# A change to a kernel

A Trainium2 kernel in raw Bass. Each change is traced through the code before it is run; then its result is given, and at the end why.

## The inputs

From the reference program:

~~~python
D_MODEL = 1024
BATCH = 1
SEQ = 1024
DEPTH = 2
GRID_W = 64
CTX_LEN = 256
CONV_W = 256
FOUR_GROUPS = 4
FOUR_GROUP_DIM = 64
FOUR_W = FOUR_GROUPS * FOUR_GROUP_DIM
N_HEADS = 8
N_KV = 2
GROUP = N_HEADS // N_KV
HEAD_DIM = 64
ATT_W = N_HEADS * HEAD_DIM
KV_W = N_KV * HEAD_DIM
MIX_W = CONV_W + FOUR_W + ATT_W
Q_START = 3 * CONV_W + FOUR_W
K_START = Q_START + ATT_W
V_START = K_START + KV_W
PROJ_W = V_START + KV_W
AXIS_DIM = HEAD_DIM // 2
ROPE_THETA = 10000.0
Q_BLOCK = 128
D_FF = 4 * D_MODEL
N_MOD = 6
EPS = 1e-6
kernel_name = "hybrid_conv_fourier_gqa_dit_block"
_drawn_inputs = setup_inputs
def setup_inputs(seed: int = 0) -> dict:
    key = jax.random.key(seed)
    ks = jax.random.split(key, 20)
    f32 = jnp.float32
    D = D_MODEL
    nrm = lambda k, shp, s: jax.random.normal(k, shp, f32) * s
    return {
        "x": nrm(ks[0], (BATCH, SEQ, D), 1.0),
        "c": nrm(ks[1], (BATCH, D), 1.0),
        "ctx": nrm(ks[2], (BATCH, CTX_LEN, D), 1.0),
        "c_ctx": nrm(ks[3], (D,), 1.0),
        "w_ada": nrm(ks[4], (DEPTH, D, N_MOD * D), D ** -0.5),
        "b_ada": nrm(ks[5], (DEPTH, N_MOD * D), 0.01),
        "w_in": nrm(ks[6], (DEPTH, D, PROJ_W), D ** -0.5),
        "conv_w": nrm(ks[7], (DEPTH, 3, CONV_W), 3 ** -0.5),
        "q_gain": 1.0 + nrm(ks[8], (DEPTH, HEAD_DIM), 0.02),
        "k_gain": 1.0 + nrm(ks[9], (DEPTH, HEAD_DIM), 0.02),
        "w_out": nrm(ks[10], (DEPTH, MIX_W, D), MIX_W ** -0.5),
        "g_pre_mix": 1.0 + nrm(ks[11], (DEPTH, D), 0.02),
        "g_post_mix": 1.0 + nrm(ks[12], (DEPTH, D), 0.02),
        "g_pre_ffn": 1.0 + nrm(ks[13], (DEPTH, D), 0.02),
        "g_post_ffn": 1.0 + nrm(ks[14], (DEPTH, D), 0.02),
        "w_ffn_up": nrm(ks[15], (DEPTH, D, D_FF), D ** -0.5),
        "w_ffn_down": nrm(ks[16], (DEPTH, D_FF, D), D_FF ** -0.5),
    }
def setup_inputs(seed=0):
    import zlib
    import numpy as np
    out = dict(_drawn_inputs(seed))
    spreads = {}
    factors = {'ctx': 5.126,
     'b_ada': 2.731,
     'q_gain': 8.0,
     'k_gain': 8.0,
     'g_pre_mix': 2.96,
     'g_post_mix': 4.04,
     'g_pre_ffn': 4.285,
     'g_post_ffn': 4.328}
    for name, (base, spread) in spreads.items():
        noise = np.random.default_rng([zlib.crc32(name.encode()), seed]).standard_normal(out[name].shape)
        drawn = base * np.exp(spread * noise) if base else spread * noise
        out[name] = __import__('jax').numpy.asarray(drawn.astype(out[name].dtype))
    for name, factor in factors.items():
        out[name] = (out[name] * factor).astype(out[name].dtype)
    return out
~~~

## The kernel

This version passes the check below. Parts that the changes do not touch are left out, as marked.

~~~python
from contextlib import ExitStack
import numpy as np
import concourse.bass as bass
from concourse import mybir
F32 = mybir.dt.float32
F32R = mybir.dt.float32r
ALU = mybir.AluOpType
ACT = mybir.ActivationFunctionType
AXX = mybir.AxisListType.X
P = 128
D = 1024
SEQ = 1024
CTX = 256
DEPTH = 2
GRID_W = 64
NK = D // P
HEADS, KV, HD = 8, 2, 64
GROUP = HEADS // KV
FF = 4 * D
BLOCK_FF = 512
BLOCKS = FF // BLOCK_FF
# ... lines 22 to 26 left out
ADA_UNITS = N_MOD * D // P
# ... lines 28 to 47 left out
        self.width = min(tokens, 512)
        self.blocks = tokens // self.width
        self.tiles = self.width // P
        self.key0 = 0 if stream else CTX
        self.keys = CTX if stream else CTX + SEQ
        self.kinds = IN_KINDS if full else [IN_KINDS[0], IN_KINDS[-1]]
# ... lines 54 to 63 left out
        self.sem, self.total, self.at = sem, 0, {}
    def plan(self, key):
        self.total += 1
        self.at[key] = self.total
# ... lines 68 to 75 left out
def backbone(nc, xT, ctxT, cols, rope, dft, weights, ada, out, scratch_x, scratch_c):
# ... lines 77 to 79 left out
    def at(name, shape, dt, kb):
        return nc.alloc_sbuf_tensor_at(name, shape, dt, offset=int(base + kb * KB))
    ctx = ExitStack()
    with ctx:
# ... lines 84 to 92 left out
        prob = at("prob", [P, 2, CTX + SEQ], F32, 32)
        pt_hi = at("pt_hi", [P, 10, 256], F32R, 42)
        pt_lo = at("pt_lo", [P, 10, 256], F32R, 52)
        o_raw = at("o_raw", [P, 2, 256], F32, 62)
        q_st = at("q_st", [P, HEADS, SEQ], F32R, 64)
        x_sb = at("x_sb", [P, NK, SEQ], F32, 64)
        x_ctx = at("x_ctx", [P, NK, CTX], F32, 64)
        k_hi = at("k_hi", [P, KV, CTX + SEQ], F32R, 96)
        k_lo = at("k_lo", [P, KV, CTX + SEQ], F32R, 106)
        v_st = at("v_st", [P, 10, KV, 2 * HD], F32R, 116)
# ... lines 103 to 121 left out
        q_inv = at("q_inv", [P, 8, HD], F32, 156 + 1 / 32)
        f4 = at("f4", [P, 8, 256], F32, 156 + 1 / 32)
        o_nat = at("o_nat", [P, 4, 512], F32, 160 + 1 / 32)
# ... lines 125 to 130 stand in the diff
        w_hi = at("w_hi", [P, SPLIT_SLOTS, UNIT], F32R, 188 + 1 / 32)
        w_lo = at("w_lo", [P, SPLIT_SLOTS, UNIT], F32R, 196 + 1 / 32)
# ... lines 133 to 138 left out
        row_max = at("row_max", [P, 4], F32, small + 1)
        row_sum = at("row_sum", [P, 4, 4], F32, small + 1 + 1 / 32)
        row_inv = at("row_inv", [P, 4], F32, small + 1 + 3 / 32)
        banks = ctx.enter_context(nc.psum_tensor("banks", [P, 8, 512], F32))
        bank = [banks[:, i, :] for i in range(8)]
        scores = banks[:, 0:5, :].rearrange("p b n -> p (b n)")
        def column(name, i=0, n=1):
            return col[:, COLUMNS[name][0] + i:COLUMNS[name][0] + i + n]
        ident = column("ident", 0, P)
# ... lines 148 to 153 left out
        hi_done, lo_done = sem("w_hi_done"), sem("w_lo_done")
        silu_done, ada_used, mod_done = sem("silu_done"), sem("ada_used"), sem("mod_done")
        act_chain, dve_chain = sem("act_chain"), sem("dve_chain")
# ... lines 157 to 163 stand in the diff
        nt_ready = signal("nt_ready")
        xh_ready = signal("xh_ready")
# ... lines 166 to 189 left out
        four_lo_done = signal("four_lo_done")
        s_done = signal("s_done")
        max_done = signal("max_done")
        exp_done = signal("exp_done")
        pt_done = signal("pt_done")
        ph_done = signal("ph_done")
        pl_done = signal("pl_done")
        o_done = signal("o_done")
        o_copied = signal("o_copied")
        fold_done = signal("fold_done")
        o_nat_done = signal("o_nat_done")
# ... lines 201 to 203 left out
        out_done = signal("out_done")
        y_done = signal("y_done")
# ... lines 206 to 210 left out
        acc_done = signal("acc_done")
        STAGES = ("pre", "post", "pre2", "post2")
# ... lines 213 to 218 stand in the diff
        def score_at(p, i):
            return (i % 2) * max(p.keys, 512)
        def score_parts(p, i):
            at0, out = score_at(p, i), []
            a = 0
            while a < p.keys:
                col0 = (at0 + a) % 512
                z = min(a + 512 - col0, p.keys)
                out.append((a, z, (at0 + a) // 512, col0))
                a = z
            if len(out) > 1 and i % 2 == 0:
                out = out[-1:] + out[:-1]
            return out
        def turns(p):
            return [(a, min(a + 4, p.keys // P)) for a in range(0, p.keys // P, 4)]
        def turn_bank(p, t, b):
            return bank[5 + (t * len(turns(p)) + b) % 2]
        def turn_before(p, t, b):
            return divmod(t * len(turns(p)) + b - 2, len(turns(p))) if t * len(turns(p)) + b >= 2 else None
        for p in passes:
# ... lines 239 to 248 stand in the diff
                            s.plan((n, ph, rb, c))
            for g, (j, rb) in enumerate(p.groups):
                kind, c = p.kinds[j]
                in_done.plan((n, g))
                if kind in ("k", "q", "u", "f"):
                    in_drained.plan((n, g))
# ... lines 255 to 317 left out
        for rb in range(2):
            total = 0
            for p in passes:
                for ph in ("pre", "post") if p.full else ("pre",):
# ... lines 322 to 327 stand in the diff
            return bank[(1 if ph == "post2" else 5) - rb]
        def is_qk(p, g):
            return 0 <= g < len(p.groups) and p.kinds[p.groups[g][0]][0] in ("k", "q")
        def cut(p, rb):
            return slice(rb * p.width, (rb + 1) * p.width)
        def x_of(p):
            return x_ctx if p.stream else x_sb
# ... lines 335 to 340 left out
        def y_of(p):
            return y_ctx if p.stream else y_lat
# ... lines 343 to 395 left out
        def _(act):
            chain = Chain()
            def split(u, used=None, key=None, extra=0, loop=None):
# ... lines 399 to 401 left out
                act.wait_ge(s_raw[u % RAW_SLOTS], loads if loop is None else loop * (16 * FFN_UNITS // RAW_SLOTS) + loads)
                act.activation(w_hi[:, u % SPLIT_SLOTS, :], raw[:, u % RAW_SLOTS, :], ACT.Copy)\
                    .then_inc(hi_done, 1)
            def load_x(p, source):
                for rb in range(p.blocks):
                    act.dma_start(x_of(p)[:, :, cut(p, rb)],
                                  source[:, cut(p, rb)].rearrange("(c p) t -> p c t", p=P)).then_inc(s_x[rb], 16)
            def source_of(p):
# ... lines 410 to 423 stand in the diff
                    for c in range(NK):
                        if ph == "pre" and c == 0:
# ... lines 426 to 432 stand in the diff
                        act.wait_ge(nt_ready.sem, nt_ready[p.n, ph, rb, c])
                        act.activation(xn_hi[:, c, cut(p, rb)], norm_t[:, c % 2, 0:p.width], ACT.Identity,
                                            bias=mods(p, shift, c)).then_inc(xh_ready.sem, 1)
            act.wait_ge(s_cols, 16)
            act.activation(silu[:, 0, :], column("cond", 0, 2 * NK), ACT.Exp, scale=-1.0).then_inc(silu_done, 1)
            split(0)
            for p in passes:
                n = p.n
                u0 = p.unit0
# ... lines 442 to 518 left out
                for r in range(parts):
                    act.wait_ge(spec_done.sem, spec_done[n, r])
                    act.activation(
                        spec[:, :, :, r:p.tokens:parts].rearrange("p f c t -> p (f c) t"),
                        bank[r % 4][:, :].rearrange("p (f c t) -> p (f c) t", f=2, c=2), ACT.Copy).then_inc(spec_copied.sem, 1)
                k = 0
                for fc in range(2):
                    for rb in range(p.blocks):
                        act.wait_ge(four_done.sem, four_done[n, fc, rb])
                        act.activation(four_hi[:, fc, cut(p, rb)], bank[4 + k % 2][:, 0:p.width], ACT.Copy,
                                            scale=float(SEQ // p.tokens) ** 0.5).then_inc(four_hi_done.sem, 1)
# ... lines 530 to 561 stand in the diff
                            act.activation(o_raw[:, m % 2, :], bank[7][:, 0:256], ACT.Copy).then_inc(o_copied.sem, 1)
                    for t in range(p.tiles):
                        act.wait_ge(ot_done.sem, ot_done[n, rb, t])
                        lo = rb * p.width + t * P
# ... lines 566 to 581 stand in the diff
                f0 = u0 + len(p.kinds) + NK
                groups = 4 * p.blocks
                def mlp(b, i, last):
                    ex = 0 if i is None else i
                    u = f0 + b * FFN_UNITS
                    for j in range(4):
                        if j:
# ... lines 589 to 593 left out
                        for rb in range(p.blocks):
                            k = j * p.blocks + rb
                            act.wait_ge(up_done.sem, up_done[n, b, j, rb] + ex * groups)
                            if k >= 2:
                                jj, rr = divmod(k - 2, p.blocks)
                                act.wait_ge(hl_done.sem, hl_done[n, b, jj, rr] + ex * groups)
                            elif b:
                                jj, rr = divmod(groups - 2 + k, p.blocks)
                                act.wait_ge(hl_done.sem, hl_done[n, b - 1, jj, rr] + ex * groups)
                            act.activation(relu[:, k % 2, 0:p.width], bank[k % 4][:, 0:p.width], ACT.Relu).then_inc(relu_done.sem, 1)
                            act.wait_ge(relu_done.sem, relu_done[n, b, j, rb] + ex * groups)
                            act.activation(h_hi[:, j, cut(p, rb)], relu[:, k % 2, 0:p.width], ACT.Square).then_inc(hh_done.sem, 1)
                    for j in range(4):
                        if u + 5 + j >= all_units and last:
                            break
                        split(u + 5 + j, down_done if j else up_done, (n, b, j - 1, p.blocks - 1, 1) if j else (n, b, 3, p.blocks - 1), ex * (2 * groups if j else groups), i)
                mlp(0, None, False)
                with act.Fori(0, BLOCKS - 2) as i:
                    mlp(1, i, False)
# ... lines 613 to 621 stand in the diff
                    act.dma_start(dest[:, cut(p, rb)].rearrange("(c p) t -> p c t", p=P),
                                  x_of(p)[:, :, cut(p, rb)]).then_inc(s_saved, 16)
        @block.vector
        def _(dve):
# ... lines 626 to 631 stand in the diff
            def prenorm(p, ph):
                gain, shift = NORM_MOD[ph]
                def low(rb, c):
                    dve.wait_ge(xh_ready.sem, xh_ready[p.n, ph, rb, c])
# ... lines 636 to 641 stand in the diff
                    for c in range(NK):
                        if c >= 2:
                            dve.wait_ge(xl_ready.sem, xl_ready[p.n, ph, rb, c - 2])
                        dve.scalar_tensor_tensor(norm_t[:, c % 2, 0:p.width], x_of(p)[:, c, cut(p, rb)],
                                                      mods(p, gain, c), row_bank(ph, rb)[:, 0:p.width],
                                                      ALU.mult, ALU.mult).then_inc(nt_ready.sem, 1)
# ... lines 648 to 692 left out
            for p in passes:
# ... lines 694 to 820 left out
                else:
                    dve.tensor_tensor(g_st[:, 0, :], f4[:, 0, :], f4[:, 1, :], ALU.add).then_inc(dve_chain, 1)
# ... lines 823 to 825 left out
                for fc in range(2):
                    for rb in range(p.blocks):
                        dve.wait_ge(four_hi_done.sem, four_hi_done[n, fc, rb])
                        dve.scalar_tensor_tensor(four_lo[:, fc, cut(p, rb)], bank[4 + k % 2][:, 0:W],
                                                      float(SEQ // p.tokens) ** 0.5,
                                                      four_hi[:, fc, cut(p, rb)].bitcast(F32),
                                                      ALU.mult, ALU.subtract).then_inc(four_lo_done.sem, 1)
                        k += 1
# ... lines 834 to 847 stand in the diff
                                dve.tensor_tensor(
# ... lines 849 to 854 stand in the diff
                                              AXX, ALU.add).then_inc(dve_chain, 1)
# ... lines 856 to 875 stand in the diff
                y = y_of(p)
                def mlp(b, i):
                    ex = 0 if i is None else i
                    for j in range(4):
                        for rb in range(p.blocks):
                            k = j * p.blocks + rb
                            dve.wait_ge(relu_done.sem, relu_done[n, b, j, rb] + ex * groups)
                            if k >= 2 or b:
                                bb, kk = (b, k - 2) if k >= 2 else (b - 1, groups - 2 + k)
                                dve.wait_ge(hl_done.sem, hl_done[(n, bb) + divmod(kk, p.blocks)] + ex * groups)
# ... lines 886 to 894 left out
                            dve.tensor_tensor(h_lo[:, j, cut(p, rb)], act2[:, k % 2, 0:W],
                                                   h_hi[:, j, cut(p, rb)].bitcast(F32), ALU.subtract).then_inc(hl_done.sem, 1)
                    for j in range(4):
                        for rb in range(p.blocks):
                            for half in range(2):
                                k = (j * p.blocks + rb) * 2 + half
                                dve.wait_ge(down_done.sem, down_done[n, b, j, rb, half] + ex * 2 * groups)
                                yc = y[:, 2 * j + half, cut(p, rb)]
                                ps = bank[4 + k % 4][:, 0:W]
                                if b == 0:
                                    dve.tensor_copy(yc, ps).then_inc(acc_done.sem, 1)
# ... lines 906 to 911 stand in the diff
                    chain.extra = i * groups
                    mlp(1, i)
                chain.extra = 0
# ... lines 915 to 920 stand in the diff
            def split_matmuls(out_ap, pairs):
                last = len(pairs) - 1
                for k, ((s_hi, s_lo), (m_hi, m_lo)) in enumerate(pairs):
                    pe.matmul(out_ap, s_hi, m_hi, start=(k == 0), stop=False)
                    pe.matmul(out_ap, s_hi, m_lo, start=False, stop=False)
                    ins = pe.matmul(out_ap, s_lo, m_hi, start=False, stop=(k == last))
                return ins
# ... lines 928 to 940 stand in the diff
                    ins = pe.matmul(row_bank(ph, rb)[:, t * P:(t + 1) * P], stat_r[:, rb, t:t + 1].to_broadcast([P, P]),
# ... lines 942 to 957 stand in the diff
                pe.wait_ge(s_ada[k], 16 * (u // ADA_SLOTS + 1))
                for i in range(NK):
                    ins = pe.matmul(bank[l][:, 2 * (u % ADA_UNITS):2 * (u % ADA_UNITS) + 2],
                                    ada_w[:, k, i * P:(i + 1) * P], silu[:, 1, 2 * i:2 * i + 2],
                                    start=(i == 0), stop=(i == NK - 1))
                ins.then_inc(ada_used, 1)
            for u in range(DEPTH * ADA_UNITS):
                modulation(u // ADA_UNITS, u, u % ADA_SLOTS, None)
            for p in passes:
                n, W, u0 = p.n, p.width, p.unit0
                norm(p, "pre")
                G = len(p.groups)
# ... lines 970 to 1035 left out
                for fc in range(2):
                    for rb in range(p.blocks):
                        if k >= 2:
                            pe.wait_ge(four_lo_done.sem, four_lo_done[(n,) + divmod(k - 2, p.blocks)])
                        for comp in range(2):
                            ins = pe.matmul(bank[4 + k % 2][:, 0:W],
                                            table[:, (N_TABLES * 2 + comp) * P:(N_TABLES * 2 + comp + 1) * P],
                                            spec[:, fc, comp, cut(p, rb)], start=(comp == 0), stop=(comp == 1))
                        ins.then_inc(four_done.sem, 1)
                        k += 1
# ... lines 1046 to 1102 stand in the diff
                            pe.wait_ge(otl_done.sem, otl_done[n, rb, t - 2])
                        for c in range(4):
                            ins = pe.transpose(bank[t % 2][:, c * P:(c + 1) * P], o_nat[:, t, c * P:(c + 1) * P], ident)
                        ins.then_inc(ot_done.sem, 1)
                    for t in range(max(0, p.tiles - 2), p.tiles):
                        pe.wait_ge(otl_done.sem, otl_done[n, rb, t])
                def mixed(i, rb):
                    for lo_k, (hi, lo) in ((4, (att_hi, att_lo)), (2, (four_hi, four_lo)), (0, (conv_hi, conv_lo))):
# ... lines 1111 to 1127 stand in the diff
                groups = 4 * p.blocks
                def mlp(b, i):
                    ex = 0 if i is None else i
                    u = f0 + b * FFN_UNITS
                    for j in range(4):
                        for rb in range(p.blocks):
                            k = j * p.blocks + rb
                            if rb == 0:
                                pe.wait_ge(lo_done, ex * FFN_UNITS + (u + j + 1))
# ... lines 1137 to 1178 left out
        at = N_TABLES * 256 + i * P
# ... lines 1180 to 1229 left out
    parts = {"ident": np.eye(P, dtype=np.float32), "rot": rot, "fold": fold, "headones": heads,
             "ones": np.ones((P, 1), np.float32), "eps": np.full((P, 1), EPS, np.float32),
             "eps_q": np.full((P, 1), HD * EPS, np.float32), "cond": cond,
             "gain": np.ascontiguousarray(gains.T), "conv": by_partition(a["conv_w"]),
             "norm": by_partition(norms), "b_ada": by_partition(a["b_ada"])}
# ... lines 1235 to 1249 left out
~~~

## The check

Each version is built for the chip and then run in the instruction-level simulator with its race detector on. The run must end, and the outputs must be finite and agree with the reference within bounds. A version can fail by a data race, a semaphore race, a deadlock, NaN or inf, wrong values, a read of memory that it has not written, or a refusal by the build. The simulator fills memory that was never written with NaN and refuses most reads of bytes that still belong to an earlier tile. The race detector takes semaphore waits and drains, with what follows from them, as order. Queue order serves between TensorE's matmuls and transposes, except in the row-tile case below; on another engine it does not order a compute instruction's write after an earlier compute instruction's read, whatever the distance. It also counts as data races, when nothing orders them, two engines on one PSUM bank and 32-partition quadrant, reads included; two matmuls from different row tiles of one tiling mode into one bank and quadrant; and two Pool instructions in which different Q7 cores both read or both write the same 16 partitions, the cores being counted from each operand's start partition. A wait on an engine's compute instruction covers its earlier compute instructions. Most reads of SBUF or PSUM bytes last written under another tensor's name are refused, padding included.

## Change 1, to the kernel above

~~~diff
--- before.py
+++ after.py
@@ -125,6 +125,7 @@
         relu = at("relu", [P, 2, 512], F32, 160 + 1 / 32)
         act2 = at("act2", [P, 2, 512], F32, 164 + 1 / 32)
         norm_t = at("norm_t", [P, 2, 512], F32, 168 + 1 / 32)
+        sq_sum = at("sq_sum", [P, 2, 512], F32, 160 + 1 / 32)
         nsq = at("nsq", [P, 2, 512], F32, 164 + 1 / 32)
         cs = at("cs", [P, 2, SEQ], F32, 164 + 1 / 32)
         raw = at("raw", [P, RAW_SLOTS, UNIT], F32, 172 + 1 / 32)
@@ -157,7 +158,8 @@
         def signal(name):
             return Signal(sem(name))
         sq_ready = signal("sq_ready")
-        stat_used = signal("stat_used")
+        sq_added = signal("sq_added")
+        stat_done = signal("stat_done")
         rs_ready = signal("rs_ready")
         ri_ready = signal("ri_ready")
         rbc_ready = signal("rbc_ready")
@@ -213,6 +215,8 @@
         def stat_order(p, ph):
             if ph == "post":
                 return [(rb, c) for c in range(NK) for rb in range(p.blocks)]
+            if ph == "post2":
+                return [(rb, c + half) for c in range(0, NK, 2) for rb in range(p.blocks) for half in range(2)]
             return [(rb, c) for rb in range(p.blocks) for c in range(NK)]
         def att_steps(p):
             return [(h, t) for h in range(HEADS) for t in range(p.tiles)]
@@ -239,10 +243,11 @@
             n = p.n
             for ph in STAGES if p.full else STAGES[:1]:
                 for rb, c in stat_order(p, ph):
-                    for s in (sq_ready, stat_used):
-                        s.plan((n, ph, rb, c))
-                for rb in range(p.blocks):
-                    for s in (rs_ready, ri_ready, rbc_ready):
+                    sq_ready.plan((n, ph, rb, c))
+                    if c:
+                        sq_added.plan((n, ph, rb, c))
+                for rb in range(p.blocks):
+                    for s in (stat_done, rs_ready, ri_ready, rbc_ready):
                         s.plan((n, ph, rb))
                     for c in range(NK):
                         for s in (nt_ready, xh_ready, xl_ready) if ph.startswith("pre") else (x_new,):
@@ -322,6 +327,10 @@
                     if rb < p.blocks:
                         total += 16
                         x_loads[p.n, ph, rb] = total
+        def added_order(p, ph):
+            return [(rb, c) for rb, c in stat_order(p, ph) if c]
+        def turn_of(p, ph, rb, c):
+            return added_order(p, ph).index((rb, c))
         def stat_bank(ph, rb):
             return bank[(3 if ph == "post2" else 7) - rb]
         def row_bank(ph, rb):
@@ -410,14 +419,18 @@
                 if p.layer == 0:
                     return ctxT if p.stream else xT
                 return scratch_c if p.stream else scratch_x
-            def squares(p, ph, rb, c, k, src):
+            def squares(p, ph, rb, c, src):
+                if c == 0:
+                    act.activation(sq_sum[:, rb, 0:p.width], src, ACT.Square).then_inc(sq_ready.sem, 1)
+                    return
+                k = turn_of(p, ph, rb, c)
                 if k >= 2:
-                    act.wait_ge(stat_used.sem, stat_used[(p.n, ph) + stat_order(p, ph)[k - 2]])
+                    act.wait_ge(sq_added.sem, sq_added[(p.n, ph) + added_order(p, ph)[k - 2]])
                 act.activation(nsq[:, k % 2, 0:p.width], src, ACT.Square).then_inc(sq_ready.sem, 1)
             def roots(p, ph, rb):
-                act.wait_ge(stat_used.sem, stat_used[p.n, ph, rb, NK - 1])
+                act.wait_ge(stat_done.sem, stat_done[p.n, ph, rb])
                 act.activation(stat_s[:, rb, 0:p.tiles], stat_bank(ph, rb)[:, 0:p.tiles],
-                                    ACT.Sqrt, bias=column("eps"), scale=1.0 / D).then_inc(rs_ready.sem, 1)
+                               ACT.Sqrt, bias=column("eps"), scale=1.0 / D).then_inc(rs_ready.sem, 1)
             def prenorm(p, ph):
                 shift = NORM_MOD[ph][1]
                 for rb in range(p.blocks):
@@ -426,7 +439,8 @@
                             act.wait_ge(s_x[rb], x_loads[p.n, ph, rb])
                         if ph == "pre2":
                             act.wait_ge(x_new.sem, x_new[p.n, "post", rb, c])
-                        squares(p, ph, rb, c, rb * NK + c, x_of(p)[:, c, cut(p, rb)])
+                        squares(p, ph, rb, c, x_of(p)[:, c, cut(p, rb)])
+                for rb in range(p.blocks):
                     roots(p, ph, rb)
                 for rb in range(p.blocks):
                     for c in range(NK):
@@ -530,32 +544,42 @@
                         k += 1
                 N = len(att_steps(p))
                 for rb in range(p.blocks):
-                    for i in range(N + 2):
-                        t = i - 1
-                        def high(b):
-                            k0, k1 = turns(p)[b]
-                            act.wait_ge(pt_done.sem, pt_done[n, rb, t, b])
-                            if t >= 2:
-                                act.wait_ge(o_done.sem, o_done[n, rb, t // 2 - 1, b])
-                            act.activation(pt_hi[:, k0:k1, (t % 2) * P:(t % 2 + 1) * P],
-                                           turn_bank(p, t, b)[:, 0:(k1 - k0) * P].rearrange("p (k q) -> p k q", q=P),
-                                           ACT.Copy).then_inc(ph_done.sem, 1)
-                        if 0 <= t < N:
-                            for b in range(len(turns(p)))[:2]:
-                                high(b)
-                        if i < N:
-                            act.wait_ge(max_done.sem, max_done[n, rb, i])
-                            if i >= 2:
-                                act.wait_ge(pt_done.sem, pt_done[n, rb, i - 2, len(turns(p)) - 1])
-                            for b, (a, z, bk, col0) in enumerate(score_parts(p, i)):
-                                act.activation(prob[:, i % 2, a:z], bank[bk][:, col0:col0 + z - a], ACT.Exp,
-                                               bias=row_max[:, i % 4:i % 4 + 1],
-                                               accum_out=row_sum[:, i % 4, b:b + 1]).then_inc(exp_done.sem, 1)
-                        if 0 <= t < N:
-                            for b in range(len(turns(p)))[2:]:
-                                high(b)
-                        if i % 2 and i >= 3:
-                            m = (i - 3) // 2
+                    def exps(i, events):
+                        parts = score_parts(p, i)
+                        for b in events:
+                            if b >= len(parts):
+                                continue
+                            if b == 0:
+                                act.wait_ge(max_done.sem, max_done[n, rb, i])
+                                if i >= 2:
+                                    act.wait_ge(pt_done.sem, pt_done[n, rb, i - 2, len(turns(p)) - 1])
+                            a, z, bk, col0 = parts[b]
+                            act.activation(prob[:, i % 2, a:z], bank[bk][:, col0:col0 + z - a], ACT.Exp,
+                                           bias=row_max[:, i % 4:i % 4 + 1],
+                                           accum_out=row_sum[:, i % 4, b:b + 1]).then_inc(exp_done.sem, 1)
+                    def high(t, b):
+                        if b >= len(turns(p)):
+                            return
+                        k0, k1 = turns(p)[b]
+                        act.wait_ge(pt_done.sem, pt_done[n, rb, t, b])
+                        if t >= 2:
+                            act.wait_ge(o_done.sem, o_done[n, rb, t // 2 - 1, b])
+                        act.activation(pt_hi[:, k0:k1, (t % 2) * P:(t % 2 + 1) * P],
+                                       turn_bank(p, t, b)[:, 0:(k1 - k0) * P].rearrange("p (k q) -> p k q", q=P),
+                                       ACT.Copy).then_inc(ph_done.sem, 1)
+                    exps(0, (0, 1, 2))
+                    for t in range(N + 1):
+                        if t < N:
+                            high(t, 0)
+                            high(t, 1)
+                        if t + 1 < N:
+                            exps(t + 1, (0, 1))
+                        if t < N:
+                            high(t, 2)
+                        if t + 1 < N:
+                            exps(t + 1, (2,))
+                        if t % 2 == 0 and t >= 2:
+                            m = t // 2 - 1
                             act.wait_ge(o_done.sem, o_done[n, rb, m, len(turns(p)) - 1])
                             if m >= 2:
                                 act.wait_ge(fold_done.sem, fold_done[n, rb, m - 2])
@@ -566,16 +590,14 @@
                         act.activation(att_hi[:, :, lo:lo + P], bank[t % 2][:, :].rearrange(
                             "p (c q) -> p c q", q=P), ACT.Copy).then_inc(oth_done.sem, 1)
                 load_x(p, source_of(p))
-                k = 0
                 for j in range(NK):
                     u = u0 + len(p.kinds) + j
                     split(u + 1, out_done if j else None, (n, j - 1, p.blocks - 1) if j else None)
                     for rb in range(p.blocks):
                         act.wait_ge(out_done.sem, out_done[n, j, rb])
                         ps = bank[(j * p.blocks + rb) % 4][:, 0:p.width]
-                        squares(p, "post", rb, j, k, ps)
+                        squares(p, "post", rb, j, ps)
                         act.activation(y_of(p)[:, j, cut(p, rb)], ps, ACT.Copy).then_inc(y_done.sem, 1)
-                        k += 1
                 for rb in range(p.blocks):
                     roots(p, "post", rb)
                 prenorm(p, "pre2")
@@ -613,9 +635,9 @@
                 mlp(BLOCKS - 1, None, True)
                 for rb, c in stat_order(p, "post2"):
                     act.wait_ge(acc_done.sem, acc_done[n, BLOCKS - 1, c // 2, rb, c % 2])
-                    squares(p, "post2", rb, c, rb * NK + c, y_of(p)[:, c, cut(p, rb)])
-                    if c == NK - 1:
-                        roots(p, "post2", rb)
+                    squares(p, "post2", rb, c, y_of(p)[:, c, cut(p, rb)])
+                for rb in range(p.blocks):
+                    roots(p, "post2", rb)
                 dest = (scratch_c if p.stream else scratch_x) if p.layer < DEPTH - 1 else out
                 for rb in range(p.blocks):
                     act.wait_ge(x_new.sem, x_new[n, "post2", rb, NK - 1])
@@ -626,6 +648,14 @@
             chain = Chain()
             def wide(ap, n):
                 return ap.rearrange("p (n o) -> p n o", o=1).to_broadcast([P, n, 2])
+            def add_square(p, ph, rb, c):
+                if c:
+                    dve.wait_ge(sq_ready.sem, sq_ready[p.n, ph, rb, c])
+                    if c > 1:
+                        dve.wait_ge(sq_added.sem, sq_added[p.n, ph, rb, c - 1])
+                    dve.tensor_tensor(sq_sum[:, rb, 0:p.width], sq_sum[:, rb, 0:p.width],
+                                      nsq[:, turn_of(p, ph, rb, c) % 2, 0:p.width], ALU.add)\
+                        .then_inc(sq_added.sem, 1)
             def inverse_roots(p, ph, rb):
                 dve.wait_ge(rs_ready.sem, rs_ready[p.n, ph, rb])
                 dve.reciprocal(stat_r[:, rb, 0:p.tiles], stat_s[:, rb, 0:p.tiles]).then_inc(ri_ready.sem, 1)
@@ -636,6 +666,8 @@
                     dve.scalar_tensor_tensor(xn_lo[:, c, cut(p, rb)], norm_t[:, c % 2, 0:p.width],
                                                   mods(p, shift, c), xn_hi[:, c, cut(p, rb)].bitcast(F32),
                                                   ALU.add, ALU.subtract).then_inc(xl_ready.sem, 1)
+                for rb, c in stat_order(p, ph):
+                    add_square(p, ph, rb, c)
                 for rb in range(p.blocks):
                     inverse_roots(p, ph, rb)
                     dve.wait_ge(rbc_ready.sem, rbc_ready[p.n, ph, rb])
@@ -834,14 +866,23 @@
                 steps = att_steps(p)
                 N = len(steps)
                 for rb in range(p.blocks):
-                    for i in range(N + 3):
-                        if i < N:
-                            dve.wait_ge(s_done.sem, s_done[n, rb, i])
-                            dve.tensor_reduce(row_max[:, i % 4:i % 4 + 1],
-                                              scores[:, score_at(p, i):score_at(p, i) + p.keys], AXX, ALU.max,
-                                              negate=True).then_inc(max_done.sem, 1)
-                        t = i - 1
-                        if 0 <= t < N:
+                    def maximum(i):
+                        dve.wait_ge(s_done.sem, s_done[n, rb, i])
+                        dve.tensor_reduce(row_max[:, i % 4:i % 4 + 1],
+                                          scores[:, score_at(p, i):score_at(p, i) + p.keys], AXX, ALU.max,
+                                          negate=True).then_inc(max_done.sem, 1)
+                    maximum(0)
+                    maximum(1)
+                    for t in range(N + 2):
+                        if t % 2 and t >= 3:
+                            m = (t - 3) // 2
+                            dve.wait_ge(fold_done.sem, fold_done[n, rb, m])
+                            for i in (2 * m, 2 * m + 1):
+                                h, tt = steps[i]
+                                dve.tensor_scalar(o_nat[:, tt, h * HD:(h + 1) * HD],
+                                                  bank[7][:, 256 + (i % 2) * HD:256 + (i % 2 + 1) * HD],
+                                                  row_inv[:, i % 4:i % 4 + 1], None, ALU.mult).then_inc(o_nat_done.sem, 1)
+                        if t < N:
                             for b, (k0, k1) in enumerate(turns(p)):
                                 dve.wait_ge(ph_done.sem, ph_done[n, rb, t, b])
                                 tok = slice((t % 2) * P, (t % 2 + 1) * P)
@@ -849,6 +890,8 @@
                                     pt_lo[:, k0:k1, tok],
                                     turn_bank(p, t, b)[:, 0:(k1 - k0) * P].rearrange("p (k q) -> p k q", q=P),
                                     pt_hi[:, k0:k1, tok].bitcast(F32), ALU.subtract).then_inc(pl_done.sem, 1)
+                            if t + 2 < N:
+                                maximum(t + 2)
                             parts = len(score_parts(p, t))
                             dve.wait_ge(exp_done.sem, exp_done[n, rb, t, parts - 1])
                             dve.tensor_reduce(row_sum[:, t % 4, 3:4], row_sum[:, t % 4, 0:parts],
@@ -856,20 +899,14 @@
                             dve.wait_ge(dve_chain, chain.step())
                             dve.reciprocal(row_inv[:, t % 4:t % 4 + 1], row_sum[:, t % 4, 3:4]).then_inc(dve_chain, 1)
                             dve.wait_ge(dve_chain, chain.step())
-                        if i % 2 == 0 and i >= 4:
-                            m = (i - 4) // 2
-                            dve.wait_ge(fold_done.sem, fold_done[n, rb, m])
-                            for t in (2 * m, 2 * m + 1):
-                                h, tt = steps[t]
-                                dve.tensor_scalar(o_nat[:, tt, h * HD:(h + 1) * HD],
-                                                  bank[7][:, 256 + (t % 2) * HD:256 + (t % 2 + 1) * HD],
-                                                  row_inv[:, t % 4:t % 4 + 1], None, ALU.mult).then_inc(o_nat_done.sem, 1)
                     for t in range(p.tiles):
                         dve.wait_ge(oth_done.sem, oth_done[n, rb, t])
                         lo = rb * W + t * P
                         dve.tensor_tensor(att_lo[:, :, lo:lo + P],
                                                bank[t % 2][:, :].rearrange("p (c q) -> p c q", q=P),
                                                att_hi[:, :, lo:lo + P].bitcast(F32), ALU.subtract).then_inc(otl_done.sem, 1)
+                for rb, c in stat_order(p, "post"):
+                    add_square(p, "post", rb, c)
                 postnorm(p, "post")
                 prenorm(p, "pre2")
                 groups = 4 * p.blocks
@@ -906,6 +943,8 @@
                                 else:
                                     dve.wait_ge(acc_done.sem, acc_done[n, b - 1, j, rb, half] + ex * 2 * groups)
                                     dve.tensor_tensor(yc, ps, yc, ALU.add).then_inc(acc_done.sem, 1)
+                                if b == BLOCKS - 1 and k:
+                                    add_square(p, "post2", *stat_order(p, "post2")[k - 1])
                 mlp(0, None)
                 n0 = chain.n
                 with dve.Fori(0, BLOCKS - 2) as i:
@@ -915,6 +954,7 @@
                 assert chain.n - n0 == groups
                 chain.n = n0 + groups * (BLOCKS - 2)
                 mlp(BLOCKS - 1, None)
+                add_square(p, "post2", *stat_order(p, "post2")[-1])
                 postnorm(p, "post2")
         @block.tensor
         def _(pe):
@@ -928,13 +968,12 @@
             def weight(u, i):
                 slot = u % SPLIT_SLOTS
                 return w_hi[:, slot, i * P:(i + 1) * P], w_lo[:, slot, i * P:(i + 1) * P]
-            def statistics(p, ph, k):
-                rb, c = stat_order(p, ph)[k]
-                pe.wait_ge(sq_ready.sem, sq_ready[p.n, ph, rb, c])
+            def statistics(p, ph, rb):
+                pe.wait_ge(sq_added.sem, sq_added[p.n, ph, rb, NK - 1])
                 for t in range(p.tiles):
-                    ins = pe.matmul(stat_bank(ph, rb)[:, t:t + 1], nsq[:, k % 2, t * P:(t + 1) * P], column("ones"),
-                                    start=(c == 0 and t == 0), stop=(c == NK - 1), skip_group_check=True)
-                ins.then_inc(stat_used.sem, 1)
+                    ins = pe.matmul(stat_bank(ph, rb)[:, t:t + 1], sq_sum[:, rb, t * P:(t + 1) * P], column("ones"),
+                                    start=True, stop=True)
+                ins.then_inc(stat_done.sem, 1)
             def spread(p, ph, rb):
                 pe.wait_ge(ri_ready.sem, ri_ready[p.n, ph, rb])
                 for t in range(p.tiles):
@@ -942,16 +981,10 @@
                                     ident, start=True, stop=True)
                 ins.then_inc(rbc_ready.sem, 1)
             def norm(p, ph):
-                order = stat_order(p, ph)
-                if ph != "post":
-                    for k in range(len(order)):
-                        statistics(p, ph, k)
-                        if order[k][1] == NK - 1 and order[k][0]:
-                            spread(p, ph, order[k][0] - 1)
-                    spread(p, ph, p.blocks - 1)
-                else:
-                    for rb in range(p.blocks):
-                        spread(p, ph, rb)
+                for rb in range(p.blocks):
+                    statistics(p, ph, rb)
+                for rb in range(p.blocks):
+                    spread(p, ph, rb)
             pe.wait_ge(s_cols, 16)
             pe.wait_ge(silu_done, 2)
             def modulation(l, u, k, loop):
@@ -1046,57 +1079,78 @@
                 steps = att_steps(p)
                 N = len(steps)
                 for rb in range(p.blocks):
-                    for i in range(N + 3):
-                        if i < N:
-                            h, tt = steps[i]
-                            q = q_st[:, h, rb * W + tt * P:rb * W + (tt + 1) * P]
-                            parts = score_parts(p, i)
-                            if i == 1 and rb == 0:
-                                pe.wait_ge(four_lo_done.sem, four_lo_done[n, 1, p.blocks - 1])
-                            if i >= 2:
-                                pe.wait_ge(exp_done.sem, exp_done[n, rb, i - 2, len(parts) - 1])
-                            for b in reversed(range(len(parts))):
-                                a, z, bk, col0 = parts[b]
-                                if b == 0 and i:
-                                    pe.wait_ge(exp_done.sem, exp_done[n, rb, i - 1, 0])
-                                for part in (k_hi, k_lo):
-                                    ins = pe.matmul(bank[bk][:, col0:col0 + z - a], q, part[:, h // GROUP, a:z],
-                                                    start=(part is k_hi), stop=(part is k_lo))
+                    def score(i, shared):
+                        h, tt = steps[i]
+                        q = q_st[:, h, rb * W + tt * P:rb * W + (tt + 1) * P]
+                        parts = score_parts(p, i)
+                        if i == 1 and rb == 0:
+                            pe.wait_ge(four_lo_done.sem, four_lo_done[n, 1, p.blocks - 1])
+                        if shared and i:
+                            pe.wait_ge(exp_done.sem, exp_done[n, rb, i - 1, 0])
+                        if not shared and i >= 2:
+                            pe.wait_ge(exp_done.sem, exp_done[n, rb, i - 2, len(parts) - 1])
+                        for a, z, bk, col0 in parts[:1] if shared else parts[1:]:
+                            for part in (k_hi, k_lo):
+                                ins = pe.matmul(bank[bk][:, col0:col0 + z - a], q, part[:, h // GROUP, a:z],
+                                                start=(part is k_hi), stop=(part is k_lo))
+                        if shared:
                             ins.then_inc(s_done.sem, 1)
-                        if i % 2 == 0 and i >= 4:
-                            m = (i - 4) // 2
+                    def transposes(t, b):
+                        if b >= len(turns(p)):
+                            return
+                        k0, k1 = turns(p)[b]
+                        last = max(e for e, (a, z, bk, col0) in enumerate(score_parts(p, t))
+                                   if a < k1 * P and z > k0 * P)
+                        pe.wait_ge(exp_done.sem, exp_done[n, rb, t, last])
+                        if turn_before(p, t, b):
+                            pe.wait_ge(pl_done.sem, pl_done[(n, rb) + turn_before(p, t, b)])
+                        for kt in range(k0, k1):
+                            ins = pe.transpose(turn_bank(p, t, b)[:, (kt - k0) * P:(kt - k0 + 1) * P],
+                                               prob[:, t % 2, kt * P:(kt + 1) * P], ident)
+                        ins.then_inc(pt_done.sem, 1)
+                    def values(m, b):
+                        if b >= len(turns(p)):
+                            return
+                        k0, k1 = turns(p)[b]
+                        kv = steps[2 * m][0] // GROUP
+                        pe.wait_ge(pl_done.sem, pl_done[n, rb, 2 * m + 1, b])
+                        if m and b == 0:
+                            pe.wait_ge(o_nat_done.sem, o_nat_done[n, rb, 2 * m - 1])
+                        for kt in range(k0, k1):
+                            pe.matmul(bank[7][:, 0:256], v_st[:, kt, kv, :], pt_hi[:, kt, :],
+                                      start=(kt == 0), stop=False)
+                            ins = pe.matmul(bank[7][:, 0:256], v_st[:, kt, kv, :], pt_lo[:, kt, :],
+                                            start=False, stop=(kt == p.keys // P - 1))
+                        ins.then_inc(o_done.sem, 1)
+                    for i in range(2):
+                        for shared in (False, True):
+                            score(i, shared)
+                    for t in range(N + 2):
+                        if t % 2 and t >= 3:
+                            m = (t - 3) // 2
                             pe.wait_ge(o_copied.sem, o_copied[n, rb, m])
                             if m:
                                 pe.wait_ge(o_nat_done.sem, o_nat_done[n, rb, 2 * m - 1])
-                            for t in range(2):
-                                ins = pe.matmul(bank[7][:, 256 + t * HD:256 + (t + 1) * HD],
-                                                o_raw[:, m % 2, t * P:(t + 1) * P],
+                            for k in range(2):
+                                ins = pe.matmul(bank[7][:, 256 + k * HD:256 + (k + 1) * HD],
+                                                o_raw[:, m % 2, k * P:(k + 1) * P],
                                                 column("fold", 0, HD), start=True, stop=True)
                             ins.then_inc(fold_done.sem, 1)
-                        t = i - 1
-                        for b, (k0, k1) in enumerate(turns(p)):
-                            if 0 <= t < N:
-                                last = max(e for e, (a, z, bk, col0) in enumerate(score_parts(p, t))
-                                           if a < k1 * P and z > k0 * P)
-                                pe.wait_ge(exp_done.sem, exp_done[n, rb, t, last])
-                                if turn_before(p, t, b):
-                                    pe.wait_ge(pl_done.sem, pl_done[(n, rb) + turn_before(p, t, b)])
-                                for kt in range(k0, k1):
-                                    ins = pe.transpose(turn_bank(p, t, b)[:, (kt - k0) * P:(kt - k0 + 1) * P],
-                                                       prob[:, t % 2, kt * P:(kt + 1) * P], ident)
-                                ins.then_inc(pt_done.sem, 1)
-                            if i % 2 and i >= 3:
-                                m = (i - 3) // 2
-                                kv = steps[2 * m][0] // GROUP
-                                pe.wait_ge(pl_done.sem, pl_done[n, rb, 2 * m + 1, b])
-                                if m and b == 0:
-                                    pe.wait_ge(o_nat_done.sem, o_nat_done[n, rb, 2 * m - 1])
-                                for kt in range(k0, k1):
-                                    pe.matmul(bank[7][:, 0:256], v_st[:, kt, kv, :], pt_hi[:, kt, :],
-                                              start=(kt == 0), stop=False)
-                                    ins = pe.matmul(bank[7][:, 0:256], v_st[:, kt, kv, :], pt_lo[:, kt, :],
-                                                    start=False, stop=(kt == p.keys // P - 1))
-                                ins.then_inc(o_done.sem, 1)
+                        if t % 2 == 0 and t:
+                            values(t // 2 - 1, 1)
+                        if t < N:
+                            transposes(t, 0)
+                            transposes(t, 1)
+                        if t % 2 == 0 and t:
+                            values(t // 2 - 1, 2)
+                        if t + 2 < N:
+                            score(t + 2, False)
+                        if t < N:
+                            transposes(t, 2)
+                        if t + 2 < N:
+                            score(t + 2, True)
+                        if t % 2 and t < N:
+                            values(t // 2, 0)
                     for t in range(p.tiles):
                         pe.wait_ge(o_nat_done.sem, o_nat_done[n, rb, N - 1])
                         if t >= 2:
@@ -1111,17 +1165,15 @@
                         if i >= lo_k:
                             return hi[:, i - lo_k, cut(p, rb)], lo[:, i - lo_k, cut(p, rb)]
                 G = NK * p.blocks
-                for g in range(G + 1):
-                    if g < G:
-                        j, rb = divmod(g, p.blocks)
-                        u = u0 + len(p.kinds) + j
-                        if rb == 0:
-                            pe.wait_ge(lo_done, u + 1)
-                        if g >= 4:
-                            pe.wait_ge(y_done.sem, y_done[(n,) + divmod(g - 4, p.blocks)])
-                        split_matmuls(bank[g % 4][:, 0:W], [(weight(u, i), mixed(i, rb)) for i in range(NK)]).then_inc(out_done.sem, 1)
-                    if g:
-                        statistics(p, "post", g - 1)
+                for g in range(G):
+                    j, rb = divmod(g, p.blocks)
+                    u = u0 + len(p.kinds) + j
+                    if rb == 0:
+                        pe.wait_ge(lo_done, u + 1)
+                    if g >= 4:
+                        pe.wait_ge(y_done.sem, y_done[(n,) + divmod(g - 4, p.blocks)])
+                    split_matmuls(bank[g % 4][:, 0:W], [(weight(u, i), mixed(i, rb)) for i in range(NK)])\
+                        .then_inc(out_done.sem, 1)
                 norm(p, "post")
                 norm(p, "pre2")
                 f0 = u0 + len(p.kinds) + NK
~~~

### Trace

1. Hunks in order.
 - `sq_sum` is added at 160+1/32, 4 KiB, on relu/o_nat/f4 bytes.
 - `stat_used` becomes `sq_added` and `stat_done`.
 - `stat_order` gets a "post2" order.
 - The planning loop, `added_order` and `turn_of` follow.
 - ACT `squares`, `roots` and `prenorm` change.
 - ACT attention becomes `exps`/`high`: prob, pt_hi, banks 5, 6, 7.
 - ACT "post" and "post2" squares change.
 - DVE gets `add_square`, and calls in `prenorm`, attention's end, `mlp` and the tail.
 - DVE attention is reordered.
 - PE `statistics` and `norm` run once per rb; attention is split into `score`, `transposes`, `values`; the output loop loses its statistics.

2. `sq_sum` memory. `act.activation(sq_sum[:, rb, 0:p.width], src, ACT.Square)` writes the full width used, under this name, before the DVE add. At c=1 the DVE waits on sq_ready of (rb,1), an ACT increment after (rb,0), so the first write is covered. In "post", o_nat's readers are PE transposes; `out_done` follows them. The 4 KiB reuses existing space. This closes.

3. Does nsq reuse hold? `turn_of` counts only c>0, and the two slots alternate. For "pre" with two blocks, turns 0 to 6 are rb 0 and 7 to 13 are rb 1. Turn 2 waits for sq_added of turn 0, turn 7 for turn 5, turn 13 for turn 11. `add_square` reads the same `turn_of(...) % 2`, so slots agree. The add's own read after write is closed by the wait on sq_added of c-1. In "post" that count may include the other rb's increments, but one engine increments in the planned order.

4. PE `statistics` waits for `sq_added[p.n, ph, rb, NK - 1]`, which covers all adds for rb. Each column is a single fp32 matmul with `start=True, stop=True`. Its start clears bits, not data (the Trainium skill's PSUM page), and nothing accumulates, so four columns in one bank stand. `roots` waits for stat_done before sq_sum is reused by the next phase. This closes.

5. Attention scores, 1280 keys. Even i: parts are bank 2 columns 0-255 (shared), bank 0, bank 1. Odd i: bank 2 columns 256-511 (shared), banks 3 and 4. PE `score(t+2, False)` waits for the last exp of t; `score(t+2, True)` waits for exp_done of (t+1, 0). ACT emits `exps(t + 1, (0, 1))` after `high(t, 1)`, whose transposes PE issues earlier in trip t. At t=0: transposes (0,0), (0,1), then score 2 nonshared, transposes (0,2), score 2 shared. All needed events precede. DVE `maximum(2)` waits s_done, after exp (1,0), so bank 2 has no ACT reader against it; the remaining exps of 1 read banks 3 and 4.

6. Attention values. `values(0,0)` at t=1, `values(0,1)` and `values(0,2)` at t=2. `high(2,b)` waits o_done (0,b); PE issues transposes (2,0) and (2,1) after values (0,1), and values (0,2) before transposes (2,2). ACT copies bank 7 at t=2; PE folds at t=3; DVE scales at the start of trip 3; `values(1,0)` at the end of trip 3 waits o_nat_done[1]. At the end t=N+1 folds m=N/2-1, and DVE's `range(N + 2)` matches. No cycle found. The context pass has one part and one turn, and the guards skip b=1, 2.

7. "post" DVE adds come after the att_lo loop. ACT's square of turn k waits for add k-2; PE waits for y_done of group g-4. ACT and DVE advance together, and PE does not wait on statistics until all groups are out. No cycle.

8. Now the last FFN block. DVE: `if b == BLOCKS - 1 and k: add_square(p, "post2", *stat_order(p, "post2")[k - 1])`. With two blocks (1024 tokens, width 512), stat_order post2 is (0,0), (0,1), (1,0), (1,1), (0,2)..., matching k=0, 1, 2, 3, 4. At k=1 the entry is (0,0): c=0, nothing is done. At k=2, after the add of k=2, the entry is (0,1): `dve.wait_ge(sq_ready.sem, ...)` for (rb 0, c 1). DVE has released k=0, 1, 2 only.

9. Which ACT instruction supplies that? The post2 squares stand after `mlp(BLOCKS - 1, None, True)`. That call ends with `split(u + 5 + j, down_done if j else up_done, (n, b, j - 1, p.blocks - 1, 1) ...)` for j=0..3. The break needs `u + 5 + j >= all_units`. With four up and four down units per FFN block, j=2 is unit u+7, the block's last down unit, still below all_units even in the final pass. So ACT must get through split j=2 first, whose key is (n, b, 1, 1, 1): down group k=(1*2+1)*2+1=7.

10. Can PE finish down group 7 then? `ps = bank[4 + k % 4]`: k=7 uses bank 7, the bank of k=3. That bank is free only after DVE's add for k=3, which is queued behind the blocked `add_square` of step 8. The lines of `split` (399-401) that use `used`, and PE's wait on acc_done in the down loop, are left out. The arguments and the four-bank rotation show what they must guard, since without the PE wait group 7 would overwrite an unread sum.

11. The loop closes: DVE at k=2 waits for ACT's square (0,1); ACT waits in split j=2 for down_done k=7; PE waits for acc_done k=3; DVE issues that after k=2. Does another path give sq_ready enough counts? Its increments come only from ACT `squares`, all queued later. Nothing else releases DVE.

12. Does the context pass escape? With one block, j=1 is k=2 and 3, and j=2 is k=4 and 5. Split j=2 needs k=3, whose bank was freed in the previous FFN block; split j=3 needs k=5, bank 5, freed by k=1. ACT passes and squares k=1, so DVE goes on. Only the two-block passes stop.

13. Weighing: attention and the early norms give no earlier fault. The first two-block pass stops in the final FFN block on every schedule, given the hidden bank wait. Were that wait absent, a race would be met instead, but the rotation makes it necessary. The forecast is a hang.

Verdict before the run: it deadlocks (chance of passing: 4 in 100).

### Result

The version deadlocked.

~~~text
DeadlockException: Deadlock detected!
simulate(): machine quiescent with 31 timeline(s) still parked — deadlock:
  core 0 I-17363: parked on SemWait { wait: SyncWait { sync_type: semaphore, id: 186, ant_name: Some("acc_done"), wait_mode: sem_ge_imm, wait_value: Some(180), wait_reg: None }, receive_overhead_ns: 29 }
  core 0 I-23261: parked on SemWait { wait: SyncWait { sync_type: semaphore, id: 127, ant_name: Some("w_lo_done"), wait_mode: sem_ge_reg, wait_value: None, wait_reg: Some("SP_tmp_419") }, receive_overhead_ns: 0 }
  core 0 I-2716: parked on SemWait { wait: SyncWait { sync_type: semaphore, id: 185, ant_name: Some("down_done"), wait_mode: sem_ge_imm, wait_value: Some(184), wait_reg: None }, receive_overhead_ns: 4 }
  core 0 I-480: parked on SemWait { wait: SyncWait { sync_type: semaphore, id: 126, ant_name: Some("w_hi_done"), wait_mode: sem_ge_reg, wait_value: None, wait_reg: Some("Pool_tmp_477") }, receive_overhead_ns: 35 }
  core 0 I-4
~~~

## Trying a fix

Steps 8 to 11 found it. `acc_done` 180 is planned for group k=3, and `down_done` 184 for k=7, of the first latent pass's last block: 64 context counts plus 112 precede it. PE and ACT are likely the parked engines. The adds must start only after ACT can leave its splits.

~~~diff
--- before.py
+++ after.py
@@ -944,6 +944,6 @@
                                     dve.wait_ge(acc_done.sem, acc_done[n, b - 1, j, rb, half] + ex * 2 * groups)
                                     dve.tensor_tensor(yc, ps, yc, ALU.add).then_inc(acc_done.sem, 1)
-                                if b == BLOCKS - 1 and k:
-                                    add_square(p, "post2", *stat_order(p, "post2")[k - 1])
+                                if b == BLOCKS - 1 and k >= groups:
+                                    add_square(p, "post2", *stat_order(p, "post2")[k - groups])
                 mlp(0, None)
                 n0 = chain.n
@@ -955,5 +955,6 @@
                 chain.n = n0 + groups * (BLOCKS - 2)
                 mlp(BLOCKS - 1, None)
-                add_square(p, "post2", *stat_order(p, "post2")[-1])
+                for rb, c in stat_order(p, "post2")[groups:]:
+                    add_square(p, "post2", rb, c)
                 postnorm(p, "post2")
         @block.tensor
~~~

With two blocks the first waiting add now follows k=9. ACT's last split needs down group 11, whose bank is free after k=7. With one block the figures are k=5, group 5 and k=1. All 16 or 8 entries are still added in planned order, so the counts hold. Relu and act2 uses end before the down sums. The left-out `split` and bank waits remain a risk, as does a fault in the reordered attention that the hang hid. Chance of passing: 86 in 100.

The patched version passed the check.

The run confirms that a lag of `groups` turns cures the deadlock; the version was not run on a chip. Not needed: "The adds must start only after ACT can leave its splits", since squares issued between splits in ACT's `mlp` would also do. "All 16 or 8 entries are still added" is false: c=0 entries add nothing, leaving 14 or 7 adds. With two blocks, 7 of the 13 adds that the change placed inside the last block's loop over the down groups now come after that loop; with one block, 3 of 6.

## Why change 1 failed

A wait is safe only if the instruction that supplies it does not stand, on its own queue, behind a wait which the blocked engine must still release, directly or through another engine. The rule comes from the code's queues and waits. A chip would hang too (not run); the Trainium skill's hang page lists unsatisfiable semaphore waits as a cause. In the passing kernel DVE's accumulation waited for no square, so it could always free the bank for the next down group.

The trace in hindsight. The forecast was right. Steps 8 to 11 decide the case and hold. Step 10 inferred the PE bank wait from left-out lines, and step 9's last unit rested on `all_units` and `FFN_UNITS`, which are not printed. The message bears out the bank wait. Its printed part is cut off before any wait on `sq_ready`, so DVE's own stop is read from the code and from these two counts. It also supports step 12, since the counts fit a context pass that finished first. The reordered attention of steps 5 and 6 was passed before the stop in the one-block pass and the first two-block pass, and the patched version, which leaves it unchanged, passed.

To carry over. When a wait on another engine's result is moved into a loop that frees what other engines need, such as PSUM banks, find where that engine issues the result and check whether an earlier wait on its queue needs a later trip of the same loop. Try it with each block count, since here one token block escapes and two do not.
